# A change to a kernel

A Trainium2 kernel in raw Bass. Each change is traced through the code before it is run; then its result is given, and at the end why.

## The inputs

From the reference program:

~~~python
D_MODEL = 1024
BATCH = 1
SEQ = 2048
DEPTH = 1
DEC_BATCH = 8
DEC_SEQ = 8
PAST_LEN = 16384
PAGE_SIZE = 128
N_MEM = 256
MIX_WIDTH = 2 * D_MODEL
ML_WIDTH = D_MODEL
ML_HEADS = 4
ML_HEAD_DIM = ML_WIDTH // ML_HEADS
CONV_CH = D_MODEL // 2
CONV_K = 3
XA_WIDTH = D_MODEL // 2
XA_HEADS = 4
XA_HEAD_DIM = XA_WIDTH // XA_HEADS
CHUNK = 64
EPS = 1e-6
IN_SIZES = [ML_WIDTH] * 5 + [ML_HEADS, ML_HEADS] + [CONV_CH] * 4 + [XA_WIDTH] * 2
IN_COLS = sum(IN_SIZES)
kernel_name = "hybrid_mlstm_shortconv_memxattn_step"
_drawn_inputs = setup_inputs
def setup_inputs(seed: int = 0) -> dict:
    key = jax.random.key(seed)
    ks = jax.random.split(key, 20)
    nrm = jax.random.normal
    f32 = jnp.float32
    x_prompt = nrm(ks[0], (BATCH, SEQ, D_MODEL), f32)
    x_sample = nrm(ks[1], (DEC_BATCH, DEC_SEQ, D_MODEL), f32)
    state_mlstm_C = 0.05 * nrm(ks[2], (DEPTH, DEC_BATCH, ML_HEADS, ML_HEAD_DIM, ML_HEAD_DIM), f32)
    state_mlstm_n = 0.5 * nrm(ks[3], (DEPTH, DEC_BATCH, ML_HEADS, ML_HEAD_DIM), f32)
    state_mlstm_m = jax.random.uniform(ks[4], (DEPTH, DEC_BATCH, ML_HEADS), f32, 0.0, 4.0)
    state_conv = 0.5 * nrm(ks[5], (DEPTH, DEC_BATCH, CONV_K - 1, CONV_CH), f32)
    cache_mem_k = nrm(ks[6], (DEPTH, DEC_BATCH, N_MEM, XA_HEADS, XA_HEAD_DIM), f32)
    cache_mem_v = nrm(ks[7], (DEPTH, DEC_BATCH, N_MEM, XA_HEADS, XA_HEAD_DIM), f32)
    mem_prompt = nrm(ks[8], (BATCH, N_MEM, D_MODEL), f32)
    g_norm = 1.0 + 0.05 * nrm(ks[9], (DEPTH, D_MODEL), f32)
    w_in = nrm(ks[10], (DEPTH, D_MODEL, IN_COLS), f32) * D_MODEL ** -0.5
    forget_bias = jnp.tile(jnp.linspace(3.0, 6.0, ML_HEADS, dtype=f32), (DEPTH, 1))
    b_if = jnp.concatenate([0.1 * nrm(ks[11], (DEPTH, ML_HEADS), f32),
                            forget_bias + 0.1 * nrm(ks[12], (DEPTH, ML_HEADS), f32)], axis=-1)
    g_head = 1.0 + 0.05 * nrm(ks[13], (DEPTH, ML_WIDTH), f32)
    conv_w = nrm(ks[14], (DEPTH, CONV_K, CONV_CH), f32) * CONV_K ** -0.5
    conv_b = 0.02 * nrm(ks[15], (DEPTH, CONV_CH), f32)
    g_mem = 1.0 + 0.05 * nrm(ks[16], (DEPTH, D_MODEL), f32)
    w_mem_kv = nrm(ks[17], (DEPTH, D_MODEL, 2 * XA_WIDTH), f32) * D_MODEL ** -0.5
    w_out = nrm(ks[18], (DEPTH, MIX_WIDTH, D_MODEL), f32) * MIX_WIDTH ** -0.5
    g_final = 1.0 + 0.05 * nrm(ks[19], (D_MODEL,), f32)
    return {"x_prompt": x_prompt, "x_sample": x_sample,
            "state_mlstm_C": state_mlstm_C, "state_mlstm_n": state_mlstm_n,
            "state_mlstm_m": state_mlstm_m, "state_conv": state_conv,
            "cache_mem_k": cache_mem_k, "cache_mem_v": cache_mem_v,
            "mem_prompt": mem_prompt,
            "g_norm": g_norm, "w_in": w_in, "b_if": b_if, "g_head": g_head,
            "conv_w": conv_w, "conv_b": conv_b, "g_mem": g_mem, "w_mem_kv": w_mem_kv,
            "w_out": w_out, "g_final": g_final}
def setup_inputs(seed=0):
    import zlib
    import numpy as np
    out = dict(_drawn_inputs(seed))
    spreads = {}
    factors = {'g_head': 2.912, 'conv_b': 8.0, 'cache_mem_k': 3.737, 'cache_mem_v': 2.917}
    for name, (base, spread) in spreads.items():
        noise = np.random.default_rng([zlib.crc32(name.encode()), seed]).standard_normal(out[name].shape)
        drawn = base * np.exp(spread * noise) if base else spread * noise
        out[name] = __import__('jax').numpy.asarray(drawn.astype(out[name].dtype))
    for name, factor in factors.items():
        out[name] = (out[name] * factor).astype(out[name].dtype)
    return out
~~~

## The kernel

This version passes the check below. Parts that the changes do not touch are left out, as marked.

~~~python
from contextlib import ExitStack
import concourse.bass as bass
from concourse import mybir
F32 = mybir.dt.float32
F32R = mybir.dt.float32r
ALU = mybir.AluOpType
ACT = mybir.ActivationFunctionType
AX = mybir.AxisListType
P = 128
D = 1024
KD = D // P
T = 2048
DB, DT = 8, 8
# ... lines 14 to 41 left out
def wait(eng, sem, value):
    if isinstance(value, int) and value <= 0:
        return
    eng.wait_ge(sem, value)
def layer(nc, x_prompt, x_sample, st_C, st_n, st_m, st_conv, mem_k, mem_v, mem_prompt,
          g_norm, w_in, b_if, g_head, conv_w, conv_b, g_mem, w_mem_kv, w_out, g_final,
# ... lines 48 to 50 left out
    with ctx:
        S = Semaphores(nc)
# ... lines 53 to 55 left out
        def sb(c, name, shape, dt=F32, side="left"):
            return c.enter_context(nc.sbuf_tensor(name, shape, dt, side=side))
        w = dict(
            qk=dram("scr_qk", (16, P, TT)), xa=dram("scr_xa", (8, P, TT)), vo=dram("scr_vo", (16, P, TT)), z=dram("scr_z", (8, P, TT)),
            yc=dram("scr_yc", (4, P, TT)), acc=dram("scr_acc", (TT, D)),
            gate=dram("scr_gate", (16, TT)), negr=dram("scr_negr", (H, TT)),
            a=dram("scr_a", (H, TT)), g=dram("scr_g", (H, TT)), ws=dram("scr_ws", (H, TT)),
            em=dram("scr_em", (H, TT)), last=dram("scr_last", (2, H * NT)), mprev=dram("scr_mprev", (H * NT,)),
            mkT=dram("scr_mkT", (P, H, NM)),
            wc=dram("scr_wc", (H * NT + H * DB,)))
        bank = [ctx.enter_context(nc.psum_tensor(f"bank{i}", [P, 512], F32)) for i in range(8)]
        ident = sb(ctx, "ident", [P, P])
        columns = gate_columns(lambda *a: sb(ctx, *a))
        raw = sb(ctx, "raw", [P, KD, 512])
        work = sb(ctx, "work", [P, 2120])
        with ExitStack() as c:
            xf = sb(c, "xf", [P, 7, 4, HALF])
        with ExitStack() as c:
            wide = sb(c, "m_wide", [P, 8 * D])
        convw = sb(ctx, "convw", [P, 2, 4, D], F32R)
        late = nc.alloc_semaphore("late_stored")
        acc_late = nc.alloc_semaphore("last_sums_stored")
        with ExitStack() as c01:
            wstage = sb(c01, "wstage", [P, D])
# ... lines 80 to 87 stand in the diff
                project(nc, S, lambda *a: sb(c, *a), bank, ident, w, xf, convw, wstage, xh, xl, rows, gm, junk, raw, work, columns, late, x_prompt,
                        x_sample, g_norm, mem_prompt, g_mem, w_mem_kv, mk_prompt, mv_prompt, w_in, w_out, b_if, g_head, conv_w, conv_b, st_conv, st_m, conv_prompt, conv_sample,
                        m_prompt, m_sample)
        S.phase_done()
        area = sb(ctx, "area", [P, AREA])
        nT = sb(ctx, "nT", [P, 2, DB * H])
        mask, smask = sb(ctx, "mask", [P, P]), sb(ctx, "smask", [P, 4 * DT])
        with ExitStack() as c:
            kv = sb(c, "s_kv", [P, 16, D])
        wmh, wml = sb(ctx, "wm_h", [P, KM, D], F32R), sb(ctx, "wm_l", [P, KM, D], F32R)
        with ExitStack() as c:
            attend(nc, S, lambda *a: sb(c, *a), bank, w, ident, raw, work, convw, late, acc_late, area, nT, mask, smask, kv, wmh, wml, work[:, 2112:2120],
                   mem_k, mem_v, mv_prompt, w_out, x_prompt, x_sample, st_n)
        S.phase_done()
        with ExitStack() as c:
            recur(nc, S, lambda *a: sb(c, *a), bank, w, ident, raw, work, wide, acc_late, area, nT, mask, smask, columns, wmh,
                  wml, g_final, st_C, C_prompt, n_prompt, C_sample, n_sample, y_prompt, y_sample)
# ... lines 105 to 115 left out
HALF = 352
PASS = 2 * HALF
PASSES = TT // PASS
ROW_TILES = [[(PASS * s + max(0, P * i - 64 * (s == 1)), 64 if i == (5, 0, 5)[s] else P) for i in range(6)]
             for s in range(PASSES)]
PRODUCTS = ("A11 B11", "S1 T1", "S2 T2", "A12 B21", "S3 T3", "S4 B22", "A22 T4")
A11, S1, S2, A12, S3, S4, A22 = range(7)
HOME = {(0, 0): A11, (0, 1): A12, (1, 0): S3, (1, 1): A22}
def pieces(s, tile):
    a, n = ROW_TILES[s][tile]
    at = a - PASS * s
    out = []
    for half in range(2):
        lo, hi = max(at, HALF * half), min(at + n, HALF * (half + 1))
        if lo < hi:
            out.append((half, lo - HALF * half, hi - lo, lo - at))
    return out
def x_rows(x_prompt, x_sample, s, tile):
# ... lines 134 to 139 stand in the diff
         ("o", 3), ("qx", 0), ("qx", 1)]
PAIRS = [job for job in ORDER if job[0] != "gate"]
UNITS_A_PASS = len(ORDER)
JOBS = [(s, kind, i) for s in range(PASSES) for kind, i in ORDER]
FIRST_COLUMN = {"qk": COL_QK, "v": COL_TM, "o": COL_TM + D, "z": COL_TM + 2 * D, "qx": COL_XA, "zx": COL_XA + 512}
LOADS, SQUARES, NORMS, BACKS, SUMS = 3, 4, 5, 6, 27
EVERY = 4
def raw_pairs(raw):
    return raw.ap().rearrange("p k n -> p (k n)").rearrange("p (r k n) -> p r k n", r=2, k=KD)
def pair_weights(w_in, kind, i):
    rows = w_in[0].rearrange("(k p) n -> p k n", p=P)
    if kind in ("u", "cv"):
        first, second = {"u": (1, 2), "cv": (0, 3)}[kind]
        return [(slice(P * j, P * (j + 1)), rows[:, :, COL_CV + a * CC + P * i:COL_CV + a * CC + P * (i + 1)])
                for j, a in enumerate((first, second))]
    at = FIRST_COLUMN[kind] + 2 * P * i
    return [(slice(0, 2 * P), rows[:, :, at:at + 2 * P])]
# ... lines 157 to 164 left out
class Counts:
    def __init__(self):
        blocks = pairs = convs = 0
# ... lines 168 to 171 left out
        for s, kind, i in JOBS:
# ... lines 173 to 175 left out
            self.block.append(blocks)
            self.free.append(list(last))
            for b in range(n):
                last[b] = blocks + b + 1
            blocks += n
# ... lines 181 to 205 left out
def project(nc, S, sb, bank, ident, w, xf, convw, wstage, xh, xl, rows, gmem, junk, raw, work, columns, late, x_prompt,
            x_sample, g_norm, mem_prompt, g_mem, w_mem_kv, mk_prompt, mv_prompt, w_in, w_out, b_if,
            g_head, conv_w, conv_b, st_conv, st_m, conv_prompt, conv_sample, m_prompt, m_sample):
    wch, wcl = convw[:, 0], convw[:, 1]
    wraw = raw_pairs(raw)
    wt = sb("wt", [P, 3, 4, P])
    wh, wl = sb("wh", [P, 7, 4, P], F32R), sb("wl", [P, 7, 4, P], F32R)
    snap = sb("snap", [P, 4, HALF])
    stage = sb("stage", [P, 2, 2, PASS])
    xin = sb("xin2", [P, D])
    gx = sb("gx2", [P, D])
    wkv = (*(stage[:, 0].rearrange("p a n -> p (a n)")[:, 0:D], stage[:, 1].rearrange("p a n -> p (a n)")[:, 0:D]),
           snap.ap().rearrange("p a n -> p (a n)")[:, 0:D])
    memT = work[:, 0:KD * NM].rearrange("p (k s) -> p k s", k=KD)
    kvs = work[:, 0:2048].rearrange("p (i n) -> p i n", i=4)
    mkT = xin[:, :].rearrange("p (h s) -> p h s", h=H)
    ss1, sd1, rs1 = (sb(n, [P, NR]) for n in ("ss1", "sd1", "rs1"))
    eps = sb("eps", [P, 1])
# ... lines 224 to 227 left out
    graw = sb("graw", [P, KD, 8])
# ... lines 229 to 255 left out
    def row_count(u):
        return P if u < 2 else ROW_TILES[0][u - 2][1]
    def moved(u):
        return sum(1 if x < 2 else len(pieces(0, x - 2)) for x in range(u + 1))
    def backs(u, kh):
        src = bank[2 * (u % 2) + kh].ap().rearrange("p (k n) -> p k n", k=4)
        if u < 2:
            return [(memT[:, 4 * kh:4 * kh + 4, u * P:(u + 1) * P], src)]
        return [(xf[:, HOME[half, kh], :, to:to + n], src[:, :, at:at + n]) for half, to, n, at in pieces(0, u - 2)]
    def place(q):
        return q % UNITS_A_PASS
    def source(q, b):
# ... lines 268 to 270 left out
        r = wraw[:, CN.pair[q] % 2]
# ... lines 272 to 278 left out
    def blocks(q):
        return 0 if q >= N else 3 if JOBS[q][1] == "gate" else 7
# ... lines 281 to 284 left out
        return at // EVERY if s < PASSES - 1 and at >= 0 and at % EVERY == 0 and at // EVERY < 6 else None
    def dest(q, n):
        s, kind, i = JOBS[q]
        c = slice(PASS * s, PASS * (s + 1))
        to, at = {"qk": (w["qk"], 2 * i), "v": (w["vo"], 2 * i), "o": (w["vo"], 8 + 2 * i), "z": (w["z"], 2 * i),
                  "qx": (w["xa"], 2 * i), "zx": (w["xa"], 4 + 2 * i), "cv": (w["yc"], i)}[kind]
        return to[at + n, :, c]
    def outputs(q):
        p = CN.pair[q] % 2
        return [[stage[:, p, n, HALF * half:HALF * (half + 1)] for half in range(2)] for n in range(2)]
    def before_write(eng, q, n):
        r = CN.pair[q]
        p = r % 2
        wait(eng, S[f"stored{p}{n}"], CN.stored[q][n])
        wait(eng, S["post"], CN.posted[q - 1][0] if q else 0)
    def turned_before(s, i):
        return sum(len(pieces(x + 1, j)) for x in range(s + 1) for j in range(6) if (x, j) < (s, i))
# ... lines 302 to 327 stand in the diff
        sp.wait_ge(S["bif_zero"], 1)
        sp.dma_start(bif[0:8, :], b_if[0].rearrange("(a b) -> a b", b=1)).then_inc(S["bif_loaded"], 16)
        def load(q):
            if q >= N or JOBS[q][1] == "gate":
                return
            r = CN.pair[q]
            if r >= 2:
                old = [x for x in range(q) if JOBS[x][1] != "gate" and CN.pair[x] == r - 2][0]
                sp.wait_ge(S["w_low"], CN.block[old] + 7)
            for cols, src in pair_weights(w_in, *JOBS[q][1:]):
                sp.dma_start(wraw[:, r % 2, :, cols], src).then_inc(S[f"raw_loaded{r % 2}"], 16)
        def store(q):
            if q < 0 or JOBS[q][1] == "gate":
                return
            kind, p = JOBS[q][1], CN.pair[q] % 2
            for n in stored_rows(kind)[::-1]:
                if kind in ("z", "zx"):
# ... lines 345 to 422 left out
        def next_stage(q):
            if q == N - 2:
                sp.wait_ge(S["post"], CN.posts)
                sources = (w["mkT"], w["xa"][0:H, :, 0:P].rearrange("f p t -> p f t"), w["yc"][:, :, 0:P].rearrange("f p t -> p f t"))
                for (a, b), src in zip(WORK_PARTS, sources):
                    sp.dma_start(work[:, a:b].rearrange("p (h t) -> p h t", h=4), src).then_inc(S["out_w_loaded"], 16)
            if q >= N - 2:
                p = CN.pair[q] % 2
                sp.wait_ge(S["w_low"], CN.block[q] + 7)
# ... lines 432 to 456 left out
    def _(pool):
        pool.memset(eps[:, :], EPS).then_inc(S["eps_ready"], 1)
        pool.memset(ident[:, :], 0.0).then_inc(S["ident_zero"], 1)
        pool.wait_ge(S["ident_zero"], 1)
        pool.affine_select(out=ident[:, :], in_=ident[:, :], compare_op=ALU.not_equal, fill=1.0, base=0,
# ... lines 462 to 464 left out
        def combine(q):
# ... lines 466 to 470 left out
            x = wraw[:, r % 2]
            b11, b12, b21, b22 = x[:, 0:4, 0:P], x[:, 0:4, P:2 * P], x[:, 4:8, 0:P], x[:, 4:8, P:2 * P]
            wait(pool, S["w_low"], old + 2 if r else 0)
            pool.tensor_tensor(wt[:, 0], b12, b11, ALU.subtract).then_inc(S["t_ready"], 1)
            pool.wait_ge(S["t_ready"], 4 * r + 1)
            wait(pool, S["w_low"], old + 3 if r else 0)
# ... lines 477 to 479 left out
            wait(pool, S["w_low"], old + 7 if r else 0)
# ... lines 481 to 489 left out
        def rstd(q):
# ... lines 491 to 503 left out
            sync(pool.tensor_scalar(ms[:, c], ms[:, c], 1.0 / D, EPS, ALU.mult, ALU.add))
# ... lines 505 to 527 left out
    def _(pe):
        def product(q, b, out, first):
            pe.wait_ge(S["w_low"], CN.block[q] + b + 1)
# ... lines 531 to 537 left out
        def gates(q):
# ... lines 539 to 541 left out
            for b, parts in ((0, ((6, A11), (7, S1))), (1, ((6, A12),)), (2, ((7, A22),))):
                pe.wait_ge(S["w_low"], CN.block[q] + b + 1)
                for where, x in parts:
                    for k in range(4):
                        pe.matmul(bank[where][:, 0:HALF], wh[:, b, k, :], xh[:, x, k, :], start=(b == 0 and k == 0), stop=False)
                        m = pe.matmul(bank[where][:, 0:HALF], wh[:, b, k, :], xl[:, x, k, :], start=False,
                                      stop=(b > 0 and k == 3))
                m.then_inc(S["product"], 1)
        def turn(q):
# ... lines 551 to 556 left out
            for k in range(KD):
                m = pe.transpose(bank[6 + k // 4][:, (k % 4) * P:(k % 4) * P + n], xin[:n, k * P:(k + 1) * P], ident[:n, :n])
            m.then_inc(S["x_turned2"], 1)
        def turn_columns(q):
# ... lines 561 to 566 left out
            for n, tile in enumerate((gi, gw, gt)):
                m = pe.transpose(bank[6][:, n * R96:(n + 1) * R96], tile[:, :], ident[:R96, :R96])
            for j in range(4):
                for n, tile in enumerate((gi, gw, gt)):
                    m = pe.matmul(bank[7][32 * j:32 * j + DT, 8 * n:8 * n + 8], tile[:, 0:DT],
                                  ident[:R96, H * NT:R96].rearrange("p (h i j) -> p j i h", h=H, i=2)[:, j], start=True,
                                  stop=True, skip_group_check=True)
            m.then_inc(S["columns_turned"], 1)
        def turn_small(q):
# ... lines 576 to 579 left out
            pe.transpose(bank[7][:, 0:88], srow, ident[:88, :88]).then_inc(S["small_turned"], 1)
        def turn_states(q):
# ... lines 582 to 585 left out
            pe.transpose(bank[7][0:72, 0:P], cnew.ap().rearrange("p s w j -> p (s w j)"), ident[:, :]).then_inc(S["states_turned"], 1)
        pe.wait_ge(S["ident_ready"], 1)
        done = [0]
        def key_values(steps):
            for m in range(done[0], done[0] + steps):
                k, st = m // 2, m % 2
                pe.wait_ge(S[f"wkv_loaded{k % 3}"], 16 * (k // 3 + 1))
                for kv in range(2):
                    last = pe.matmul(bank[4 + 2 * st + kv][:, :], memT[:, k, st * P:(st + 1) * P],
                                     wkv[k % 3][:, kv * 512:(kv + 1) * 512], start=(k == 0), stop=(k == KD - 1))
                if st:
                    last.then_inc(S["wkv_used"], 1)
            done[0] += steps
        for u in range(NR):
            n, p = row_count(u), u % 2
            pe.wait_ge(S["rows_normed"], u + 1)
            if u >= 2:
                pe.wait_ge(S["back0"], moved(u - 2))
# ... lines 604 to 610 stand in the diff
                pe.wait_ge(S["back1"], 2)
            if u:
                key_values(1)
        key_values(2 * KD - NR + 1)
        def turn_mem_keys():
            pe.wait_ge(S["kv_copied"], 4)
            for st in range(2):
                for h in range(H):
                    m = pe.transpose(bank[4 + st][:, h * P:(h + 1) * P], kvs[:, 2 * st, h * P:(h + 1) * P], ident[:, :])
                m.then_inc(S["key_turned"], 1)
        for q in range(N):
            if JOBS[q][1] == "gate":
                if q == 1:
                    turn_mem_keys()
                gates(q)
                continue
            if q == 2:
                pe.wait_ge(S["mkT_ready"], 2)
            r = CN.pair[q]
            b, g, h = (bank[3 * (r % 2) + x][:, 0:HALF] for x in range(3))
            wait(pe, S["snap"], 4 * (r - 1))
            product(q, 0, b, True)
            wait(pe, S["out_dve"], 3 * (r - 2) + 2 if r >= 2 else 0)
            product(q, 1, g, True)
            pe.wait_ge(S["snap"], 4 * r + 1)
            product(q, 2, b, False)
            wait(pe, S["out_dve"], 3 * (r - 1))
            product(q, 3, h, True)
            pe.wait_ge(S["snap"], 4 * r + 3)
            product(q, 4, b, False)
            product(q, 5, g, False)
            pe.wait_ge(S["out_dve"], 3 * r + 1)
            product(q, 6, h, True)
            turn(q)
            turn_small(q)
            turn_states(q)
            turn_columns(q)
# ... lines 648 to 654 stand in the diff
            elif b in (0, 3, 5):
                act.wait_ge(S[f"raw_loaded{CN.pair[q] % 2}"], CN.loaded[q])
            else:
                act.wait_ge(S["t_ready"], made(q, b))
            wait(act, S["product"], CN.free[q][b])
            act.activation(halves(q, b)[0], source(q, b), ACT.Copy).then_inc(S["w_high"], 1)
        def x_high(q, b):
            if first_of_pass(q):
                s = q // UNITS_A_PASS
                if b == 0:
                    act.wait_ge(S["s_made"], 4 * s)
                act.wait_ge(S["product"], CN.block[q - 1] + b + 1)
                act.activation(xh[:, b], xf[:, b], ACT.Copy).then_inc(S["x_high"], 1)
        def evacuate(q, i):
            s, kind, _ = JOBS[q]
            if kind == "gate":
                if i == 2:
# ... lines 672 to 677 left out
                    for half in range(2):
                        act.activation(gst[:, HALF * half:HALF * (half + 1)], bank[6 + half][0:16, 0:HALF], ACT.Identity,
# ... lines 680 to 684 left out
            b, g = (bank[3 * (r % 2) + x][:, 0:HALF] for x in range(2))
            if i in (0, 1, 2, 4):
# ... lines 687 to 692 left out
                act.activation(snap[:, n, :], g if n == 1 else b, ACT.Copy).then_inc(S["snap"], 1)
# ... lines 694 to 718 left out
        def gate_chain(q):
# ... lines 720 to 730 left out
            if at == 24:
                act.wait_ge(S["columns_turned"], 1)
                for n, name in enumerate(("gc", "wsc", "emc")):
                    act.activation(columns[name][:, :, :], bank[6][:, n * R96:n * R96 + H * NT].rearrange("p (h c) -> p h c", h=H),
                                   ACT.Copy).then_inc(S["columns_made"], 1)
                act.wait_ge(S["gate_set"], 7)
                for j in range(4):
                    rows = slice(32 * j, 32 * j + DT)
                    act.activation(columns["sg"][rows], bank[7][rows, 0:24].rearrange("p (n i h) -> p n i h", n=3, i=2),
                                   ACT.Copy).then_inc(S["columns_made"], 1)
        def small_back(q):
            if q == 3:
                act.wait_ge(S["small_turned"], 1)
                act.activation(small[:, :], bank[7][:, 0:88], ACT.Copy).then_inc(S["small_ready"], 1)
                act.activation(work[:, 2112:2120], bank[7][:, 0:8], ACT.Copy).then_inc(S["small_ready"], 1)
            if q == G + 19:
                act.wait_ge(S["states_turned"], 1)
                act.activation(crow, bank[7][0:72, 0:P], ACT.Copy).then_inc(S["crow_ready"], 1)
        def conv_weight(q):
            at = q - G - 4
            if at >= 0 and at % 6 == 0 and at // 6 < 4:
                k = at // 6
                act.wait_ge(S["wstage_loaded"], 16 * (k + 1))
                act.activation(wch[:, k, :], wstage[:, :], ACT.Copy).then_inc(S["wc_high"], 1)
        def squares(q):
# ... lines 756 to 761 left out
            act.wait_ge(S["x_loaded"], 16 * (6 * s + i + 1))
            wait(act, S["x_rstd"], 6 * s + i)
            done = turned_before(s, i)
            wait(act, S["x_back0"], done)
            wait(act, S["x_back1"], done)
            for half in range(2):
                act.activation(bank[6 + half][:n, :], xin[:n, 512 * half:512 * (half + 1)], ACT.Square,
                               accum_out=ss[:n, i, half:half + 1]).then_inc(S["x_squared"], 1)
        def back(q):
            i = turned_tile(q, BACKS)
            if i is None:
                return
            s = q // UNITS_A_PASS
            act.wait_ge(S["x_turned2"], 6 * s + i + 1)
            wait(act, S["x_high"], 7 * (s + 1) if s else 0)
            wait(act, S["x_low"], 7 * (s + 1))
            src = bank[6].ap().rearrange("p (k n) -> p k n", k=4)
            for half, to, n, at in pieces(s + 1, i):
# ... lines 780 to 788 stand in the diff
            act.wait_ge(S["x_turned"], u + 1)
            for dst, src in backs(u, 0):
                act.activation(dst, src, ACT.Copy).then_inc(S["back0"], 1)
        def first_high(b):
            if b in (S1, S2, S3, S4):
                act.wait_ge(S["s_ready"], {S1: 1, S2: 2, S3: 3, S4: 4}[b])
            else:
                act.wait_ge(S["back0"], moved(NR - 1))
# ... lines 797 to 802 stand in the diff
                rows_back(u - 1)
        rows_back(NR - 1)
        for b in range(3):
# ... lines 806 to 818 stand in the diff
                    st, kv = n // 2, n % 2
                    dst = (mk_prompt, mv_prompt)[kv][0, 0].rearrange("s h d -> s (h d)")[st * P:(st + 1) * P, :]
                    act.dma_start(dst, kvs[:, n, :]).then_inc(S["kv_stored"], 16)
            if q == 1 and i == 0:
                for st in range(2):
                    act.wait_ge(S["key_turned"], st + 1)
                    act.activation(mkT[:, :, st * P:(st + 1) * P], bank[4 + st].ap().rearrange("p (h s) -> p h s", h=H),
                                   ACT.Copy).then_inc(S["mkT_ready"], 1)
                act.wait_ge(S["mkT_ready"], 2)
                act.dma_start(w["mkT"], mkT).then_inc(S["kv_stored"], 16)
        for q in range(N):
            for i in range(7):
# ... lines 831 to 837 stand in the diff
                    squares(q)
                    back(q)
                if i == 5:
                    conv_weight(q)
            gate_chain(q)
        for i in range(3):
            post(N - 1, i)
        act.wait_ge(S["columns_made"], 7)
    @block.vector
    def _(dve):
# ... lines 848 to 854 stand in the diff
            dve.tensor_tensor(low, source(q, b), high.bitcast(F32), ALU.subtract).then_inc(S["w_low"], 1)
        def x_low(q, b):
            if first_of_pass(q):
                s = q // UNITS_A_PASS
                dve.wait_ge(S["x_high"], 7 * s + b + 1)
                dve.tensor_tensor(xl[:, b], xf[:, b], xh[:, b].bitcast(F32), ALU.subtract).then_inc(S["x_low"], 1)
        def evacuate(q, i):
            if JOBS[q][1] == "gate" or i not in (3, 5, 6):
                return
            r = CN.pair[q]
            g, h = (bank[3 * (r % 2) + x][:, 0:HALF] for x in (1, 2))
            (c11, c21), (c12, c22) = outputs(q)
            out, src, add, n = {3: (c11, h, 0, 0), 5: (c12, g, 2, 1), 6: (c21, h, 3, 0)}[i]
            dve.wait_ge(S["product"], CN.block[q] + i + 1)
            dve.wait_ge(S["snap"], 4 * r + add + 1)
            before_write(dve, q, n)
            dve.tensor_tensor(out, src, snap[:, add, :], ALU.add).then_inc(S["out_dve"], 1)
# ... lines 872 to 1002 left out
        def norm(q):
# ... lines 1004 to 1011 left out
            dve.scalar_tensor_tensor(xin[:n, :], xin[:n, :], rs[:n, i:i + 1], gx[:n, :], ALU.mult,
                                     ALU.mult).then_inc(S["x_normed"], 1)
        def back(q):
            i = turned_tile(q, BACKS)
            if i is None:
                return
            s = q // UNITS_A_PASS
            dve.wait_ge(S["x_turned2"], 6 * s + i + 1)
            src = bank[7].ap().rearrange("p (k n) -> p k n", k=4)
            for half, to, n, at in pieces(s + 1, i):
                dve.tensor_copy(xf[:, HOME[half, 1], :, to:to + n], src[:, :, at:at + n]).then_inc(S["x_back1"], 1)
        for tile, value in ((gi, MASKED), (gf, 0.0), (gz, 0.0), (gi2, 0.0), (gf2, 0.0)):
            dve.memset(tile[:, :], value).then_inc(S["gate_set"], 1)
        dve.memset(columns["sg"][:, 0:2], 0.0).then_inc(S["gate_set"], 1)
        dve.memset(columns["sg"][:, 2:3], 1.0).then_inc(S["gate_set"], 1)
        def norm_rows(u):
            n, c = row_count(u), slice(u, u + 1)
            dve.wait_ge(S["std_ready"], u + 1)
            dve.reciprocal(rs1[:n, c], sd1[:n, c]).then_inc(S["rstd_ready"], 1)
# ... lines 1031 to 1037 stand in the diff
            for dst, src in backs(u, 1):
                dve.tensor_copy(dst, src).then_inc(S["back1"], 1)
        def first_low(b):
            dve.wait_ge(S["x_high"], b + 1)
            dve.tensor_tensor(xl[:, b], xf[:, b], xh[:, b].bitcast(F32), ALU.subtract).then_inc(S["x_low"], 1)
        def combine_rows(b):
            at = (S1, S2, S3, S4).index(b)
            if at:
                dve.wait_ge(S["s_ready"], at)
            else:
                dve.wait_ge(S["back0"], moved(NR - 1))
                dve.wait_ge(S["back1"], moved(NR - 1))
# ... lines 1050 to 1057 stand in the diff
        first_low(0)
        combine_rows(S2)
        first_low(1)
        first_low(2)
        for b in range(3):
            w_low(0, b)
        first_low(3)
        w_low(0, 3)
        combine_rows(S3)
        first_low(4)
        w_low(0, 4)
        combine_rows(S4)
        first_low(5)
        w_low(0, 5)
        first_low(6)
        w_low(0, 6)
        dve.wait_ge(S["graw_loaded"], 16)
        dve.tensor_tensor(gd[:, :, :], graw[:, 4:8, :], graw[:, 0:4, :], ALU.subtract).then_inc(S["gd_ready"], 1)
        for q in range(N):
            for i in range(7):
                evacuate(q, i)
                post(q - 1, i)
                gate_chain(q, i)
                if i == 0:
                    conv_weight(q)
                if i == 3:
# ... lines 1084 to 1090 stand in the diff
    ctx.close()
TILES = NT + 1
SAMPLE_JOBS = {7: 0, 11: 1}
AREA = 8200
def tile_slots(area):
    br = [area[:, at:at + 1024].rearrange("p (a h t) -> p a h t", a=2, h=H) for at in (0, 4096)]
    vo = area[:, 1024:3072].rearrange("p (f t) -> p f t", f=16)
    z = area[:, 3072:4096].rearrange("p (f t) -> p f t", f=8)
    v1 = [area[:, at:at + 1028].rearrange("p (h e) -> p h e", h=H) for at in (5120, 6148)]
    return br, vo, z, v1, area[:, 7176:8200]
def load_gates(sp, w, br, t, sem):
    c = slice(t * P, (t + 1) * P)
    sp.dma_start(br[t % 2][:, 0, :, :], w["negr"][:, c].partition_broadcast(P)).then_inc(sem, 16)
    sp.dma_start(br[t % 2][:, 1, :, :], w["a"][:, c].partition_broadcast(P)).then_inc(sem, 16)
def load_rows(sp, w, name, tile, t, sem):
    sp.dma_start(tile, w[name][:, :, t * P:(t + 1) * P].rearrange("f p t -> p f t")).then_inc(sem, 16)
def attend(nc, S, sb, bank, w, ident, raw, work, convw, late, acc_late, area, nT, mask, smask, kv, wmh, wml, gh, mem_k, mem_v, mv_prompt, w_out,
# ... lines 1108 to 1111 left out
    late_h, late_l = sb("x_wx_h", [P, 4, D], F32R), sb("x_wx_l", [P, 4, D], F32R)
# ... lines 1113 to 1115 left out
    res = sb("x_res", [P, 2, D])
    yh, yl = sb("x_yh", [P, KM, P], F32R), sb("x_yl", [P, KM, P], F32R)
    nrow = sb("x_nrow", [DB * H, HD])
    wst_other = sb("x_wst", [P, D])
# ... lines 1120 to 1157 left out
    def _(sp):
# ... lines 1159 to 1170 left out
        def load_x(t):
            if t < TILES:
                wait(sp, S[f"acc_stored{t % 2}"], 16 * (t // 2))
                src = tile_rows(x_rows, t) if t < NT else x_smp
                sp.dma_start(res[0:width(t), t % 2, :], src).then_inc(S[f"x_loaded{t % 2}"], 16)
# ... lines 1176 to 1188 left out
        for t in range(TILES):
# ... lines 1190 to 1208 left out
            if t == NT - 1:
# ... lines 1210 to 1213 left out
                load_rows(sp, w, "vo", vo, 0, S["first_loaded"])
                load_rows(sp, w, "z", z, 0, S["first_loaded"])
# ... lines 1216 to 1243 left out
    def _(pe):
# ... lines 1245 to 1267 left out
        def turn_p(n):
            pe.wait_ge(S["p_ready"], 4 * n + 4)
            wait(pe, S["pT_ready"], 2 * n)
            for g in range(4):
                for s in range(2):
                    m = pe.transpose(bank[TURN[g // 2]][:, (g % 2) * NM + s * P:(g % 2) * NM + (s + 1) * P],
                                     pr[:, g, s * P:(s + 1) * P], ident[:, :])
# ... lines 1275 to 1296 left out
        def turn_pv(i):
            pe.wait_ge(S["s_pv_copied"], i + 1)
            pe.wait_ge(S["s_KT_ready"], s_turned[0])
            for j in range(4):
                m = pe.transpose(bank[SPARE][:, j * P:(j + 1) * P], pvs[:, j, :], ident[:, :])
            m.then_inc(S["s_pv_turned"], 1)
        s_turned = [0]
        def turn_n():
            pe.wait_ge(S["s_n_loaded"], 16)
            for d in range(2):
                m = pe.transpose(bank[SPARE][:, d * DB * H:(d + 1) * DB * H], nrow[:, d * P:(d + 1) * P],
                                 ident[:DB * H, :DB * H])
            m.then_inc(S["s_n_turned"], 1)
        def turn_k(b, half):
# ... lines 1311 to 1316 left out
            for h in (2 * half, 2 * half + 1):
                for s in range(2):
                    m = pe.transpose(bank[SPARE][:, (h % 2) * NM + s * P:(h % 2) * NM + (s + 1) * P],
                                     kraw[:, b % 4, s, h * XD:(h + 1) * XD], ident[:, :])
# ... lines 1321 to 1373 left out
    def _(act):
        def wx_high(k):
            act.activation(wxh[k], late_weights(raw)[:, k - 4, :], ACT.Copy).then_inc(S["wx_high"], 1)
        def conv_high(t):
            if t < TILES:
                wait(act, S[f"yc_loaded{t % 2}"], 16 * ((t + 1) // 2))
                wait(act, S["cv_used"], t)
                act.activation(yh[:, 0:4, 0:width(t)], yc[t % 2][:, :, 0:width(t)], ACT.Copy).then_inc(S["cv_high"], 1)
        def xa_high(t):
# ... lines 1383 to 1387 left out
            act.activation(yh[:, 4:8, 0:width(t)], xst[:, :, :] if t < NT else sy[:, :, :], ACT.Copy).then_inc(S["xa_high"], 1)
        def exps(n):
# ... lines 1390 to 1393 left out
            for g in range(4):
                act.activation(pr[:, g, :], bank[SCORE[g // 2]][:, (g % 2) * NM:(g % 2 + 1) * NM], ACT.Exp,
                               bias=nb[:, g:g + 1], scale=XA_SCALE, accum_out=sums[:, g:g + 1]).then_inc(S["exp_ready"], 1)
        def p_back(n):
            wait(act, S["pv_summed"], sum(k == "t" for k, _ in jobs[:n]))
            wait(act, S["s_pv_summed"], sum(k == "s" for k, _ in jobs[:n]))
            for i in range(2):
                act.wait_ge(S["p_turned"], 2 * n + i + 1)
                act.activation(pT[:, 2 * i:2 * i + 2, :, :],
                               bank[TURN[i]].ap().rearrange("p (h s t) -> p h s t", h=2, s=2), ACT.Copy).then_inc(S["pT_ready"], 1)
        def key_back(b, half):
            if 0 <= b < DB:
                act.wait_ge(S["s_K_turned"], 2 * b + half + 1)
                act.activation(KT[:, b, 2 * half:2 * half + 2, :], bank[SPARE].ap().rearrange("p (h s) -> p h s", h=2),
                               ACT.Copy).then_inc(S["s_KT_ready"], 1)
        def wm_high(k):
            if 0 <= k < KM:
# ... lines 1411 to 1413 left out
                act.activation(wmh[:, k, :], wst[k % 2], ACT.Copy, scale=gh[:, k:k + 1]).then_inc(S["wm_high"], 1)
# ... lines 1415 to 1423 left out
        for t in range(TILES):
# ... lines 1425 to 1429 left out
            for n in todo:
# ... lines 1431 to 1435 left out
                else:
# ... lines 1437 to 1439 left out
                    act.activation(pvs.rearrange("p j e -> p (j e)"), bank[PV][:, :], ACT.Copy).then_inc(S["s_pv_copied"], 1)
# ... lines 1441 to 1443 left out
            if t == 0:
                act.wait_ge(S["s_n_turned"], 1)
                act.activation(nT[:, :, :], bank[SPARE][:, 0:2 * DB * H].rearrange("p (d r) -> p d r", d=2),
                               ACT.Copy).then_inc(S["s_n_copied"], 1)
# ... lines 1448 to 1450 left out
    def _(dve):
# ... lines 1452 to 1465 left out
        def xa_low(t):
            dve.wait_ge(S["xa_high"], t + 1)
            src = xst[:, :, :] if t < NT else sy[:, :, :]
            dve.tensor_tensor(yl[:, 4:8, 0:width(t)], src, yh[:, 4:8, 0:width(t)].bitcast(F32),
# ... lines 1470 to 1540 left out
def recur(nc, S, sb, bank, w, ident, raw, work, wide, acc_late, area, nT, mask, smask, columns, wmh, wml, g_final, st_C, C_prompt,
# ... lines 1542 to 1555 left out
    junk = wide[:, 6144:7168]
# ... lines 1557 to 1561 left out
    gf = sb("m_gf", [P, D])
# ... lines 1563 to 1616 left out
    def _(sp):
# ... lines 1618 to 1628 left out
        def values(t):
            if 0 < t < NT:
                sp.wait_ge(S["vo_turned"], 4 * t)
                load_rows(sp, w, "vo", vo, t, S["vo_loaded"])
        def gates(t):
            if 0 < t < NT:
                sp.wait_ge(S["y_split"], 2 * t)
                load_rows(sp, w, "z", z, t, S["z_loaded"])
# ... lines 1637 to 1675 left out
    def _(pool):
# ... lines 1677 to 1707 left out
        def out_norm(t):
            power("out_squared", t + 1, oss[:, t:t + 1], oms[:, t:t + 1], ors[:, t:t + 1], 1.0 / D, "out_rstd")
# ... lines 1710 to 1728 left out
    def _(pe):
        def turn_keys(t):
# ... lines 1731 to 1735 left out
            for i in range(8):
                m = pe.transpose(bank[1 + i // 4][:, (i % 4) * P:(i % 4 + 1) * P], qk[:, p, 8 + i, :], ident[:, :])
# ... lines 1738 to 1793 left out
        def turn_vo(t, a):
# ... lines 1795 to 1801 left out
            for i in range(8 * a, 8 * a + 8):
                b = vo_bank(t, i // 4)
                m = pe.transpose(bank[b][:, (i % 4) * P:(i % 4 + 1) * P], vo[:, i, :], ident[:, :])
                if i % 4 == 3:
                    m.then_inc(S["vo_turned"], 1)
        def unit_turn_vo(u):
            pe.wait_ge(*unit_loads(u))
            pe.wait_ge(S["v_ready"], 2 * (2 * u + 1) + 2)
            for a in range(4):
                m = pe.transpose(bank[3][:, a * P:(a + 1) * P], svo[a], ident[:, :])
            m.then_inc(S["s_vo_turned"], 1)
        def turn_y(t):
# ... lines 1814 to 1817 left out
            for i in range(8):
                m = pe.transpose(bank[3 + i // 4][:, (i % 4) * P:(i % 4 + 1) * P],
                                 th[t % 2][:, i * P:(i + 1) * P], ident[:, :])
                if i % 4 == 3:
                    m.then_inc(S["y_turned"], 1)
        def turn_n():
            pe.wait_ge(S["s_n_kept"], UNITS)
            pe.wait_ge(S["s_y_out"], 2 * UNITS)
            for d in range(2):
                m = pe.transpose(bank[SPARE][:DB * H, d * P:(d + 1) * P], nT[:, d, :], ident[:, :])
            m.then_inc(S["s_n_back"], 1)
        def unit_front(t, u):
# ... lines 1830 to 1833 left out
            for d in range(2):
                pe.transpose(bank[SPARE][:, d * P:(d + 1) * P], skp[:, p, d, :], ident[:, :])
# ... lines 1836 to 1854 left out
        def unit_turn_y(t, u):
            pe.wait_ge(S["s_y_ready"], u + 1)
            wait(pe, S["C_updated"], updates_before(t + 1))
            for d in range(2):
                m = pe.transpose(bank[SPARE][:, d * P:(d + 1) * P], so[:, u % 2, d * P:(d + 1) * P], ident[:, :])
# ... lines 1860 to 1898 left out
    def _(act):
# ... lines 1900 to 1905 left out
        def keys(t):
# ... lines 1907 to 1909 left out
            for h in range(H):
                act.wait_ge(S["k_turned"], 2 * t + h // 2 + 1)
                act.activation(kw[:, h, :], bank[1 + h // 2][:, (h % 2) * HD:(h % 2 + 1) * HD], ACT.Copy,
                               scale=wsc[:, h, t:t + 1]).then_inc(S["kw_ready"], 1)
        def squares(t):
# ... lines 1915 to 1917 left out
            for h in range(H):
                act.wait_ge(S["t1_ready"], 4 * t + h + 1)
                wait(act, S["squares_ready"], 4 * t + h)
                act.activation(junk[:, 0:HD], th[p][:, h * HD:(h + 1) * HD], ACT.Square,
                               scale=rden[:, h:h + 1], accum_out=ssq[:, h:h + 1]).then_inc(S["squares_ready"], 1)
        def out_square(s):
# ... lines 1924 to 1926 left out
            act.activation(junk[r, :], acc[r, s % ACC, :], ACT.Square, accum_out=oss[r, s:s + 1]).then_inc(S["out_squared"], 1)
        def vo_back(t):
# ... lines 1929 to 1932 left out
            for a in range(2):
                act.wait_ge(S["vo_turned"], 4 * t + a + 1)
                act.activation(v1[p][:, 2 * a:2 * a + 2, 0:HD], bank[vo_bank(t, a)].ap().rearrange("p (h e) -> p h e", h=2),
                               ACT.Copy).then_inc(S["v_ready"], 1)
# ... lines 1937 to 1941 left out
        def unit_vo_back(u):
# ... lines 1943 to 1947 left out
            for j in range(4):
                rows = slice(32 * j, 32 * j + DT)
                act.activation(sv[rows, p, j, 0:HD], bank[3][rows, 0:HD], ACT.Copy).then_inc(S["s_v_ready"], 1)
            act.activation(so[:, p, :], bank[3][:, HD:2 * HD], ACT.Tanh, scale=0.5).then_inc(S["s_vo_ready"], 1)
        def y_high(t):
            wait(act, S["out_summed"], 2 * t if t < NT - 1 else 2 * (NT - 1))
            for i in range(2):
                act.wait_ge(S["y_gated"], 2 * t + i + 1)
                act.activation(yh[:, 4 * i:4 * i + 4, :], z[:, 4 * i:4 * i + 4, :], ACT.Copy).then_inc(S["y_high"], 1)
# ... lines 1957 to 1961 left out
        def unit_front(u):
# ... lines 1963 to 1969 left out
            act.activation(skw[:, :, :], bank[SPARE][:, 0:2 * P].rearrange("p (d x) -> p d x", d=2), ACT.Copy,
                           scale=swsc[:, i, h:h + 1]).then_inc(S["s_kw_ready"], 1)
        def unit_square(u):
# ... lines 1973 to 1976 left out
            act.activation(junk[:, 0:HD], so[:, u % 2, :], ACT.Square, scale=srden[:, :],
                           accum_out=sssq[:, :]).then_inc(S["s_squared"], 1)
# ... lines 1979 to 2003 left out
        act.activation(syh[:, :, :], sy[:, :, :], ACT.Copy).then_inc(S["s_y_high"], 1)
        act.wait_ge(S["s_n_back"], 1)
        act.activation(nrow[:, :], bank[SPARE][:DB * H, 0:HD], ACT.Copy).then_inc(S["s_n_out"], 1)
# ... lines 2007 to 2173 left out
_INS = ["x_prompt", "x_sample", "state_mlstm_C", "state_mlstm_n", "state_mlstm_m", "state_conv", "cache_mem_k",
        "cache_mem_v", "mem_prompt", "g_norm", "w_in", "b_if", "g_head", "conv_w", "conv_b", "g_mem", "w_mem_kv",
        "w_out", "g_final"]
_OUTS = [(1, T, D), (DB, DT, D), (1, 1, H, HD, HD), (1, 1, H, HD), (1, 1, H), (1, 1, 2, CC), (1, 1, NM, H, XD),
# ... lines 2178 to 2189 left out
~~~

## The check

Each version is built for the chip and then run in the instruction-level simulator with its race detector on. The run must end, and the outputs must be finite and agree with the reference within bounds. A version can fail by a data race, a semaphore race, a deadlock, NaN or inf, wrong values, a read of memory that it has not written, or a refusal by the build. The simulator fills memory that was never written with NaN and refuses most reads of bytes that still belong to an earlier tile.

## Change 1, to the kernel above

~~~diff
--- before.py
+++ after.py
@@ -80,8 +80,8 @@
             spare = sb(c01, "spare", [P, 640])
             xh = sb(c01, "xh", [P, 7, 4, HALF], F32R)
             with ExitStack() as c:
-                sb(c, "xl_front", [P, 28 * HALF - 6 * D])
-                rows = sb(c, "rows", [P, 4, D])
+                sb(c, "xl_front", [P, 28 * HALF - (SLOTS + 2) * D])
+                rows = sb(c, "rows", [P, SLOTS, D])
                 gm, junk = sb(c, "gm", [P, D]), sb(c, "junk", [P, D])
             xl = sb(c01, "xl", [P, 7, 4, HALF], F32R)
             with ExitStack() as c:
@@ -134,6 +134,7 @@
     a, n = ROW_TILES[s][tile]
     return x_prompt[0, a:a + n, :] if a < T else x_sample.rearrange("b t d -> (b t) d")
 NR = 8
+SLOTS = 7
 ORDER = [("v", 0), ("gate", 0), ("v", 1), ("u", 0), ("qk", 0), ("cv", 0), ("qk", 1), ("u", 1), ("qk", 2), ("cv", 1),
          ("qk", 3), ("u", 2), ("qk", 4), ("cv", 2), ("qk", 5), ("u", 3), ("qk", 6), ("cv", 3), ("qk", 7), ("z", 0),
          ("v", 2), ("z", 1), ("v", 3), ("z", 2), ("o", 0), ("z", 3), ("o", 1), ("zx", 0), ("o", 2), ("zx", 1),
@@ -302,26 +303,26 @@
     @block.sync
     def _(sp):
         def load_rows(u):
-            wait(sp, S["x_turned"], u - 3)
+            wait(sp, S["x_turned"], u - SLOTS + 1)
             src = mem_prompt[0, u * P:(u + 1) * P, :] if u < 2 else x_rows(x_prompt, x_sample, 0, u - 2)
-            sp.dma_start(rows[:row_count(u), u % 4, :], src).then_inc(S[f"rows_loaded{u % 4}"], 16)
+            sp.dma_start(rows[:row_count(u), u % SLOTS, :], src).then_inc(S[f"rows_loaded{u % SLOTS}"], 16)
         def load_kv(k):
             wait(sp, S["wkv_used"], k - 2)
             sp.dma_start(wkv[k % 3], w_mem_kv[0, k * P:(k + 1) * P, :]).then_inc(S[f"wkv_loaded{k % 3}"], 16)
         load_rows(0)
         sp.dma_start(gmem[:, :], row_bcast(g_mem[0], P)).then_inc(S["gm_loaded"], 16)
         load_rows(1)
+        load_rows(2)
         load_kv(0)
         sp.dma_start(gx[:, :], row_bcast(g_norm[0], P)).then_inc(S["gain_loaded"], 16)
-        load_rows(2)
         load_rows(3)
+        load_rows(4)
         load_kv(1)
-        load_rows(4)
         load_rows(5)
-        sp.dma_start(wraw[:, 0, :, :], pair_weights(w_in, *PAIRS[0])[0][1]).then_inc(S["raw_loaded0"], 16)
         load_rows(6)
         load_kv(2)
         load_rows(7)
+        sp.dma_start(wraw[:, 0, :, :], pair_weights(w_in, *PAIRS[0])[0][1]).then_inc(S["raw_loaded0"], 16)
         for k in range(3, KD):
             load_kv(k)
         sp.dma_start(graw[:, :, :], w_in[0, :, COL_IF:COL_IF + 8].rearrange("(k p) n -> p k n", p=P)).then_inc(S["graw_loaded"], 16)
@@ -604,7 +605,7 @@
                 pe.wait_ge(S["back1"], moved(u - 2))
             for k in range(KD):
                 m = pe.transpose(bank[2 * p + k // 4][:, (k % 4) * P:(k % 4) * P + n],
-                                 rows[:n, u % 4, k * P:(k + 1) * P], ident[:n, :n])
+                                 rows[:n, u % SLOTS, k * P:(k + 1) * P], ident[:n, :n])
             m.then_inc(S["x_turned"], 1)
             if u == 1:
                 pe.wait_ge(S["back0"], 2)
@@ -648,7 +649,7 @@
     @block.scalar
     def _(act):
         def w_high(q, b):
-            if b >= blocks(q):
+            if not 0 <= b < blocks(q):
                 return
             if JOBS[q][1] == "gate":
                 act.wait_ge(S["gd_ready"], 1)
@@ -780,9 +781,9 @@
                 act.activation(xf[:, HOME[half, 0], :, to:to + n], src[:, :, at:at + n], ACT.Copy).then_inc(S["x_back0"], 1)
         def square_rows(u):
             n, c = row_count(u), slice(u, u + 1)
-            act.wait_ge(S[f"rows_loaded{u % 4}"], 16 * (u // 4 + 1))
+            act.wait_ge(S[f"rows_loaded{u % SLOTS}"], 16 * (u // SLOTS + 1))
             wait(act, S["rows_squared"], u)
-            act.activation(junk[:n, :], rows[:n, u % 4, :], ACT.Square, accum_out=ss1[:n, c]).then_inc(S["rows_squared"], 1)
+            act.activation(junk[:n, :], rows[:n, u % SLOTS, :], ACT.Square, accum_out=ss1[:n, c]).then_inc(S["rows_squared"], 1)
             act.wait_ge(S["rows_squared"], u + 1)
             act.activation(sd1[:n, c], ss1[:n, c], ACT.Sqrt, scale=1.0 / D, bias=eps[:n, :]).then_inc(S["std_ready"], 1)
         def rows_back(u):
@@ -797,6 +798,8 @@
                 act.wait_ge(S["back1"], moved(NR - 1))
             act.activation(xh[:, b], xf[:, b], ACT.Copy).then_inc(S["x_high"], 1)
         act.wait_ge(S["eps_ready"], 1)
+        act.activation(sd1[:, 0:1], eps[:, :], ACT.Sqrt).then_inc(S["sqrt_table"], 1)
+        act.wait_ge(S["sqrt_table"], 1)
         for u in range(NR):
             square_rows(u)
             if u:
@@ -806,13 +809,18 @@
             first_high(b)
         for b in range(3):
             w_high(0, b)
-        for b in range(3, 7):
+        for b in (3, 4):
             first_high(b)
             w_high(0, b)
-        act.wait_ge(S["wkv_used"], KD)
-        for i in range(4):
-            act.activation(kvs[:, i, :], bank[4 + i][:, :], ACT.Copy).then_inc(S["kv_copied"], 1)
         def memory_out(q, i):
+            if q == 0 and i == 2:
+                for b in (5, 6):
+                    first_high(b)
+                    w_high(0, b)
+            if q == 0 and i == 3:
+                act.wait_ge(S["wkv_used"], KD)
+                for n in range(4):
+                    act.activation(kvs[:, n, :], bank[4 + n][:, :], ACT.Copy).then_inc(S["kv_copied"], 1)
             if q == 0 and i in (3, 5):
                 act.wait_ge(S["kv_copied"], 4)
                 for n in (i - 3, i - 2):
@@ -831,7 +839,7 @@
                 evacuate(q, i)
                 memory_out(q, i)
                 post(q - 1, i)
-                w_high(q + 1, i)
+                w_high(q + 1, i - 3 if q == 0 else i)
                 x_high(q + 1, i)
                 if i == 3:
                     small_back(q)
@@ -848,7 +856,7 @@
         ch = Chain(dve, S["p_step"])
         dve.memset(bif[:, :], 0.0).then_inc(S["bif_zero"], 1)
         def w_low(q, b):
-            if b >= blocks(q):
+            if not 0 <= b < blocks(q):
                 return
             dve.wait_ge(S["w_high"], CN.block[q] + b + 1)
             high, _, low = halves(q, b)
@@ -1031,7 +1039,7 @@
             dve.wait_ge(S["rstd_ready"], u + 1)
             if u in (0, 2):
                 dve.wait_ge(S["gain_loaded" if u else "gm_loaded"], 16)
-            dve.scalar_tensor_tensor(rows[:n, u % 4, :], rows[:n, u % 4, :], rs1[:n, c], (gmem if u < 2 else gx)[:n, :],
+            dve.scalar_tensor_tensor(rows[:n, u % SLOTS, :], rows[:n, u % SLOTS, :], rs1[:n, c], (gmem if u < 2 else gx)[:n, :],
                                      ALU.mult, ALU.mult).then_inc(S["rows_normed"], 1)
         def rows_back(u):
             dve.wait_ge(S["x_turned"], u + 1)
@@ -1050,8 +1058,10 @@
             first, second, op = ((S3, A22, ALU.add), (S1, A11, ALU.subtract), (A11, S3, ALU.subtract), (A12, S2, ALU.subtract))[at]
             dve.tensor_tensor(xf[:, b], xf[:, first], xf[:, second], op).then_inc(S["s_ready"], 1)
         for u in range(NR):
+            if u == 2:
+                rows_back(1)
             norm_rows(u)
-            if u:
+            if u not in (0, 2):
                 rows_back(u - 1)
         rows_back(NR - 1)
         combine_rows(S1)
@@ -1084,7 +1094,7 @@
                     back(q)
                 if i == 4:
                     norm(q)
-                w_low(q + 1, i)
+                w_low(q + 1, i - 3 if q == 0 else i)
                 x_low(q + 1, i)
         for i in range(7):
             post(N - 1, i)
~~~

### Trace

1. Hunks in order.
- `layer`: `xl_front` shrinks, `rows` grows from 4 to `SLOTS` slots; both lie under `xl`.
- `SLOTS = 7` is added at module level.
- SP: `load_rows` uses seven slots, semaphores `rows_loaded0..6` and wait `x_turned` at u-6. Loads are reordered and the first `wraw` load moves after `load_rows(7)`.
- PE: the transpose source slot is `u % SLOTS`.
- Act: `w_high` accepts negative b. `square_rows` is reindexed. A Sqrt warm-up writes `sd1[:, 0:1]` and increments `sqrt_table`. `first_high`/`w_high` 5 and 6 and the `kv_copied` copies move into `memory_out(0, 2)` and `(0, 3)`. `w_high(1, ·)` shifts by three trips.
- DVE: `w_low` gets the same guard and shift, `norm_rows` is reindexed, and `rows_back(1)` goes before `norm_rows(2)`.

2. Space. `28 * HALF` is 9856 words. After: front 9856 - 9216 = 640, rows 7168, gm and junk 2048, total 9856. Before: 3712 + 4096 + 2048 = 9856. `xl` is 9856 words, so the footprint is unchanged.

3. The overlay moved: `xl[:, 0]` is words 0..1407 and slot 0 is 640..1663. Does `first_low(0)` overwrite live rows? It waits `x_high` 1. `first_high(0)` follows `act.wait_ge(S["back0"], moved(NR - 1))`, and `rows_back(7)` on Act waits `x_turned` 8. All row transposes have ended. Norm reads of gm precede `rows_normed`, which PE waited for. Junk writes precede `act.wait_ge(S["rows_squared"], u + 1)` on Act. Every old reader and writer is before `x_high`.

4. Slot reuse happens once: u=7 uses slot 0. SP waits `x_turned` 7-7+1 = 1. The chain for u=0 is load, square, `std_ready`, norm, `rows_normed`, transpose, `x_turned`. So Act's read, DVE's in-place write and PE's read are all finished. Act waits `rows_loaded0` for 16*(7//7+1) = 32, and u=0 waited 16 before that second load could be issued. For u=1..6 the wait is non-positive, and each slot is fresh with a target of 16.

5. Can SP block itself? At `load_rows(7)` it needs `x_turned` 1, which needs rows 0 and `gmem`, both issued earlier. PE at u=1 calls `key_values(1)`, needing `wkv_loaded0`, also issued earlier; `gain_loaded` is too. `load_kv(2)` has a wait of 0. The `wraw` load is first needed at `w_high(0, 0)` and by Pool's `combine`, and nothing that produces `x_turned` 1 uses it.

6. The DVE row loop: norm0; norm1, back0; back1, norm2; norm3, back2; and so on to norm7, back6, then back7. Each back appears once and in order. `rows_back(1)` waits `x_turned` 2, needing `rows_normed` 2, already given. PE's u=1 transposes precede its `back1` wait of 2, so no cycle. At u=2 PE waits `back1` for `moved(0)` = 1; at u=3 for 2. The counts match.

7. The warm-up: `eps` is written by Pool and `eps_ready` is waited. `sd1[:, 0:1]` is [P,1] in SBUF, legal for ScalarE. The later write of the same column follows `act.wait_ge(S["sqrt_table"], 1)`, and DVE reads it only after `std_ready`. The four new semaphore names go through `S[...]`, whose class is left out; seven and one more of the same kind are modest against the 256 on the core, of which some are reserved.

8. Act before the main loop now does highs 0..4. Does DVE stall in a cycle at `first_low(5)`, which needs `x_high` 6? Act gets there after `evacuate(0, 2)`, which needs product 3. PE needs `w_low` 3, lows 0..2 of x, and snap 1. DVE has already issued `first_low` 0..4 and `w_low(0, 0..4)`, all fed by Act's preloop work. Snap 1 comes from Act i=0. Thus product 3 completes with DVE parked at `first_low(5)`. `first_high(5)` needs `s_ready` 4, and `combine_rows(S4)` stands before that stop.

9. Continuing q=0. Act i=2 issues highs 5 and 6; DVE completes lows 5 and 6, then `gd_ready`. PE product b=3 has `w_low` 4; b=4 has snap 3; b=5 needs `w_low` 6; b=6 needs `out_dve` 1, produced by DVE i=3 from product 4 and snap 1. Act i=4 makes snap 4 from product 5. DVE i=5 needs product 6 and i=6 needs product 7 with snap 4. No wait points backwards.

10. The shift: at i=3,4,5 Act calls `w_high(1, 0..2)`, at i=6 b=3, which equals `blocks(1)` = 3 and returns. All three gate blocks are made, in the same order. `CN.free[1]` for those is 1, 2, 3 products. Act i=3 needs `gd_ready`, which depends only on highs made at i=2. DVE i=3 then waits `w_high` 8. For q ≥ 1 the index is plain i, so `w_high(2, ·)` is intact.

11. The removed preloop wait `act.wait_ge(S["wkv_used"], KD)` also protected aliases: `wkv[2]` is the first 1024 words of `snap`, and `wkv[0..1]` lie in `stage`. Does `evacuate(0, 0)` now write `snap` while PE still reads k=5 weights there? Act's printed part shows `snap[:, n, :]` taken from bank 0, whose data exists only after the first product; the exact wait line is among those left out. PE issues all sixteen `key_values` steps before q=0, and the Trainium skill's TensorE page states that MATMULs start and complete in program order. A product increment therefore proves the key/value reads ended, and their DMA landed because PE waited `wkv_loaded2` for 32. DVE's stage writes wait `S["product"]` at `CN.block[q] + i + 1` in print.

12. Moved kv copies: `kvs` overlays `memT` in `work`; the copies still wait `wkv_used` 8. They read banks 4..7 while q=0 uses banks 0..2. PE's next writers of 4..7 are `turn_mem_keys` and `gates` at q=1, after `pe.wait_ge(S["kv_copied"], 4)`. `turn` at q=0 has no tile, as its offset would be negative. `key_turned` and `mkT_ready` keep their places; q=2 uses banks 3..5 after `mkT_ready` 2. The stores at i=3 and 5 wait `kv_copied` 4, and the loop name `n` does not disturb i.

13. Weighing. No value is computed differently; only order and slots move. The riskiest new access is Act's write of `snap` over `wkv[2]` without the old wait, closed by PE program order plus the product increment, subject to the unseen line in `evacuate`. Next is `xl[:, 0]` over slot 0, closed by the `back0` wait in `first_high`. No cycle or race appears on the printed lines, so the forecast is that the version passes.

Verdict before the run: it passes the check (chance of passing: 86 in 100).

### Result

The version passed the check. It also gave the right result on a Trainium2 chip.

## Why change 1 passed

A near version deadlocked:

~~~text
DeadlockException: Deadlock detected!
simulate(): machine quiescent with 15 timeline(s) still parked — deadlock:
  Core 0: ACT waits for DVE, DVE waits for ACT.
  Core 0: ACT is stuck at I-12054 (EventSemaphore, just before kernel.py:661): gd_ready_0 (Sem185) is 0 and must be >= 1. DVE I-15857 (TensorTensor, kernel.py:1085) would add 1, but comes 4 instructions after I-15849, where DVE is stuck.
  Core 0: DVE is stuck a
~~~

From that version to this one:

~~~diff
--- before.py
+++ after.py
@@ -650,5 +650,5 @@
     def _(act):
         def w_high(q, b):
-            if b >= blocks(q):
+            if not 0 <= b < blocks(q):
                 return
             if JOBS[q][1] == "gate":
@@ -814,5 +814,5 @@
             w_high(0, b)
         def memory_out(q, i):
-            if q == 0 and i == 1:
+            if q == 0 and i == 2:
                 for b in (5, 6):
                     first_high(b)
@@ -840,5 +840,5 @@
                 memory_out(q, i)
                 post(q - 1, i)
-                w_high(q + 1, i)
+                w_high(q + 1, i - 3 if q == 0 else i)
                 x_high(q + 1, i)
                 if i == 3:
@@ -857,5 +857,5 @@
         dve.memset(bif[:, :], 0.0).then_inc(S["bif_zero"], 1)
         def w_low(q, b):
-            if b >= blocks(q):
+            if not 0 <= b < blocks(q):
                 return
             dve.wait_ge(S["w_high"], CN.block[q] + b + 1)
@@ -1095,5 +1095,5 @@
                 if i == 4:
                     norm(q)
-                w_low(q + 1, i)
+                w_low(q + 1, i - 3 if q == 0 else i)
                 x_low(q + 1, i)
         for i in range(7):
~~~

The risk is a cycle between Act and DVE during q=0. DVE makes `gd_ready` only after `first_low(5)` and `first_low(6)`, which wait for `x_high` 6 and 7. Act now raises those two inside `memory_out(0, ·)`.

The gate block's `w_high(1, b)` waits for `gd_ready` 1, so it must stand after `first_high(6)` on Act. `w_high(q + 1, i - 3 if q == 0 else i)`, with the guard `if not 0 <= b < blocks(q)`, makes i=0..2 return and puts b=0 at i=3. Highs 5 and 6 come at i=2.

The near version called `w_high(1, 0)` at i=0, one trip before its own `first_high(5)` at i=1. The message shows Act parked on `gd_ready_0` at 0, needing 1, with DVE I-15857 as the producer behind I-15849. The text breaks off there; DVE's stop is likely the `x_high` wait of `first_low(5)`.

The rule comes from the code: each engine runs its own list in order, so a wait placed before the instruction that feeds its producer never ends.

Moving the highs from i=1 to i=2 does not by itself remove the cycle, because i=0 would still block. Shifting only Act was not run. The chip run also gave the right result.

The trace in hindsight. Step 10 decided it, with steps 8 and 9: DVE parks at `first_low(5)`, highs 5 and 6 come at i=2, and the gate weights come at i=3.

Step 10 has one false phrase, "depends only on highs made at i=2". `gd_ready` also needs `dve.wait_ge(S["graw_loaded"], 16)`. That load stands behind `load_kv(7)`, whose wait is `wkv_used` 5, and PE finishes all 8 before q=0, so it adds no cycle.

Step 11 rested on the left-out wait in Act's `evacuate`. Step 12's claim that `turn` has no tile at q=0 rested on left-out lines. Step 7 left the `S` class unseen. The pass shows that the build and simulator accept these; the chip run gave the right values.

To carry over. When work that feeds another engine is moved from before a loop into one of its trips, check that every wait the mover meets earlier in the loop has a producer that does not itself need the moved work.
